# A change to a kernel

A Trainium2 kernel in Tile. Each change is traced through the code before it is run; then its result is given, and at the end why.

## The inputs

From the reference program:

~~~python
D_MODEL = 1024
BATCH = 1
SEQ = 256
DEPTH = 1
SSM_WIDTH = D_MODEL
SSM_GROUP = 16
SSM_GROUPS = SSM_WIDTH // SSM_GROUP
SSM_STATE = 64
SSM_CHUNK = 128
DT_MIN = 1e-3
DT_MAX = 1e-1
HEAD_DIM = 64
HEADS_PER_GROUP = D_MODEL // 128
DILATED_GROUPS = ((128, 1), (512, 4), (2048, 16))
N_DIL = len(DILATED_GROUPS)
ATTN_WIDTH = HEADS_PER_GROUP * HEAD_DIM
QKV_WIDTH = N_DIL * ATTN_WIDTH
ROPE_DIM = HEAD_DIM // 4
ROPE_THETA = 500000.0
Q_BLOCK = 128
NEG_INF = -1e30
EPS = 1e-6
SPLITS = (SSM_WIDTH, SSM_WIDTH, QKV_WIDTH, QKV_WIDTH, QKV_WIDTH, ATTN_WIDTH, D_MODEL, D_MODEL)
IN_WIDTH = sum(SPLITS)
HG_HEADS = 4
HG_DK = 128
HG_DV = 128
HG_WIDTH = HG_HEADS * HG_DK
HG_CHUNK = 64
DA_HEADS = 4
DA_HEAD = 64
DA_VDIM = 2 * DA_HEAD
DA_QK_WIDTH = DA_HEADS * 2 * DA_HEAD
DA_WIDTH = DA_HEADS * DA_VDIM
ROPE_THETA_2 = 10000.0
N_GROUPS = 4
EXPERTS_PER_GROUP = 8
N_EXPERTS = N_GROUPS * EXPERTS_PER_GROUP
TOP_K = 2
D_FF_EXPERT = 512
MOE_BLOCK = 128
def setup_inputs(seed=0):
    out = dict(first_inputs(seed))
    for name, value in second_inputs(seed + 1).items():
        if name != "x":
            out[name + "_2"] = value
    return out
def setup_inputs(seed=0):
    import zlib
    import numpy as np
    out = dict(_drawn_inputs(seed))
    spreads = {}
    factors = {'norm_w': 3.113,
     'lam_re': 200.0,
     'lam_im': 2.731,
     'b_re': 2.885,
     'b_im': 4.164,
     'c_im': 2.961,
     'q_norm_w': 3.795,
     'k_norm_w': 4.434,
     'hg_out_norm_2': 28.88,
     'da_k_norm_2': 15.481,
     'da_out_norm_2': 107.351,
     'b_router_group_2': 29.112,
     'b_router_expert_2': 31.856,
     'norm_mix_2': 2.956,
     'da_q_norm_2': 4.734,
     'norm_moe_2': 7.776}
    for name, (base, spread) in spreads.items():
        noise = np.random.default_rng([zlib.crc32(name.encode()), seed]).standard_normal(out[name].shape)
        drawn = base * np.exp(spread * noise) if base else spread * noise
        out[name] = __import__('jax').numpy.asarray(drawn.astype(out[name].dtype))
    for name, factor in factors.items():
        out[name] = (out[name] * factor).astype(out[name].dtype)
    return out
~~~

## The kernel

This version passes the check below. Parts that the changes do not touch are left out, as marked.

~~~python
import math
from collections import deque
import numpy as np
import concourse.bass as bass
import concourse.tile as tile
from concourse import mybir
F32 = mybir.dt.float32
F32R = mybir.dt.float32r
I32 = mybir.dt.int32
AF = mybir.ActivationFunctionType
ALU = mybir.AluOpType
AX = mybir.AxisListType.X
PSUM = bass.MemoryType.PSUM
T = 256
DM = 1024
# ... lines 16 to 35 left out
C_KEEP = _columns(C_OFF, [("ident", 128), ("iota", 256), ("rev", 8), ("tok", 2)])
# ... lines 37 to 75 left out
class Heap:
# ... lines 77 to 85 left out
    def alloc(self, *shape, must=True, top=False, low=False):
        size = int(np.prod(shape))
        nu = -(-size // self.UNIT)
        if self.minor is not None and nu <= 4:
            b = self.minor.alloc(*shape, must=False)
            if b is not None:
                return b
        step = 8 if nu >= 8 else self.step
        best = None
        aligned = (top or low) and nu >= 16
        starts = range((self.n - nu) % 16 if aligned else 0, self.n - nu + 1, 16 if aligned else step)
        for s in starts:
            if any(self.used[s:s + nu]):
                continue
            key = -s if top else s if low else (s + nu > self.soft, max(self.freed[s:s + nu]), s)
            if best is None or key < best[0]:
                best = (key, s)
        if best is None:
            if must:
                raise RuntimeError(f"heap full: {size} of {sum(not u for u in self.used) * self.UNIT} free")
            return None
        s = best[1]
        for i in range(s, s + nu):
            self.used[i] = True
        self.peak = max(self.peak, sum(self.used))
        return Buf(self, s, nu, shape, size)
# ... lines 112 to 115 left out
class Slots:
# ... lines 117 to 133 left out
    def alloc(self, *shape, must=True, top=False, low=False, dt=F32R):
        size = int(np.prod(shape))
        nu = -(-size // Heap.UNIT)
        best = None
        for i, (o, n) in enumerate(zip(self.first, self.sizes)):
            if self.dt[i] != dt and any(self.used[o:o + n]):
                continue
            for s in range(o, o + n - nu + 1, min(nu, 8)):
                if any(self.used[s:s + nu]):
                    continue
                key = (0 if low else self.dt[i] != dt, 0 if low else max(self.freed[s:s + nu]), s)
                if best is None or key < best[0]:
                    best = (key, i, s)
        if best is None:
            if must:
                raise RuntimeError(f"slots full: {size}")
            return None
        _, i, s = best
        self.make(i, dt)
        for u in range(s, s + nu):
            self.used[u] = True
        self.peak = max(self.peak, sum(self.used))
        return Buf(self, s, nu, shape, size)
# ... lines 157 to 176 left out
    def free(self):
        h = self.heap
        h.clock += 1
        for i in range(self.s, self.s + self.nu):
            assert h.used[i]
            h.used[i] = False
            h.freed[i] = h.clock
# ... lines 184 to 195 left out
class Kernel:
    def __init__(self, tc, I, out, dbg=None, cap=CAP, stop=None):
        self.tc, self.nc, self.I, self.out, self.dbg, self.cap, self.stop = tc, tc.nc, I, out, dbg, cap, stop
        nc = self.nc
        self.V, self.A, self.G, self.PE = nc.vector, nc.scalar, nc.gpsimd, nc.tensor
# ... lines 201 to 204 left out
        (eng or self.V).tensor_tensor(out=out, in0=a, in1=b, op=op)
    def mul(self, out, a, b, eng=None):
        self.tt(out, a, b, ALU.mult, eng)
    def add(self, out, a, b, eng=None):
        self.tt(out, a, b, ALU.add, eng)
    def sub(self, out, a, b, eng=None):
        self.tt(out, a, b, ALU.subtract, eng)
    def ts(self, out, a, s1, op0, s2=None, op1=None, eng=None):
        kw = dict(op1=op1) if op1 is not None else {}
        (eng or self.V).tensor_scalar(out=out, in0=a, scalar1=s1, scalar2=s2, op0=op0, **kw)
    def stt(self, out, a, s, b, op0, op1):
        self.V.scalar_tensor_tensor(out=out, in0=a, scalar=s, in1=b, op0=op0, op1=op1)
    def act(self, out, a, func, **kw):
        self.A.activation(out, a, func, **kw)
    def small(self, *shape, name="sm"):
        return self.ring.take(*shape)
    def psum(self, kind, *shape):
        n = int(np.prod(shape))
        t = self.pp.tile([128, n], F32, name=kind, tag=kind)
        return shaped(t, shape)
# ... lines 225 to 244 left out
    def exp_small(self, out, x):
        n = x.shape[1]
        xc = self.small(n, name="exc")
        self.ts(xc, x, 88.0, ALU.min, -87.0, ALU.max)
        k = self.small(n, name="exk")
        self.ts(k, xc, 1.4426950408889634, ALU.mult, MAGIC, ALU.add)
        self.ts(k, k, -MAGIC, ALU.add)
        r = self.small(n, name="exr")
        self.stt(r, k, -LN2_1, xc, ALU.mult, ALU.add)
        self.stt(r, k, -LN2_2, r, ALU.mult, ALU.add)
        p = self.small(n, name="exp")
        self.ts(p, r, 1.0 / 40320, ALU.mult)
        for c in (5040.0, 720.0, 120.0, 24.0, 6.0, 2.0, 1.0):
            self.stt(p, p, 1.0 / c, r, ALU.add, ALU.mult)
        e = self.small(n, name="exe")
        self.ts(e.bitcast(I32), k, 127.0, ALU.add, 8388608.0, ALU.mult)
        self.stt(out, p, 1.0, e, ALU.add, ALU.mult)
    def sincos(self, cos, sin, x):
        n = x.shape[1]
        k = self.small(n, name="sck")
        self.ts(k, x, INV2PI, ALU.mult, MAGIC, ALU.add)
        self.ts(k, k, -MAGIC, ALU.add)
        r = self.small(n, name="scr")
        self.stt(r, k, -TWO_PI_1, x, ALU.mult, ALU.add)
        self.stt(r, k, -TWO_PI_2, r, ALU.mult, ALU.add)
        self.stt(r, k, -TWO_PI_3, r, ALU.mult, ALU.add)
        self.ts(r, r, PI_IN, ALU.min, -PI_IN, ALU.max)
        self.act(sin, r, AF.Sin)
        a = self.small(n, name="sca")
        self.stt(a, r, -1.0, r, ALU.mult, ALU.min)
# ... lines 275 to 277 left out
    def cmul(self, ore, oim, ar, ai, br, bi, t, eng=None, imneg=False):
# ... lines 279 to 281 left out
        self.sub(ore, t1, t2, eng)
        self.mul(t1, ar, bi, eng)
        self.mul(t2, ai, br, eng)
        self.add(oim, t1, t2, eng)
    def stream(self, order):
# ... lines 287 to 307 stand in the diff
        self.lo_n = getattr(self, "lo_n", 0) + 1
        return self.G if (self.lo_n * self.pool_num) % self.pool_den < self.pool_num else self.V
    def next_weights(self, key):
        while not self.ready:
            if not self.loaded:
                self.pull_load()
            self.pull_split()
        k2, hi, lo = self.ready.popleft()
        assert k2 == key, (k2, key)
        return hi, lo
    def advance(self):
        for _ in range(2):
            while len(self.loaded) < self.depth_load and self.wq:
                self.pull_load()
            while len(self.ready) < self.depth_split and self.loaded:
                self.pull_split()
    def prefetch(self):
        self.pf_due += self.pf_rate
        if not self.wq and self.WR not in self.mheaps:
            self.mheaps.append(self.WR)
        while self.pf_due >= 1:
            if len(self.mw) >= self.pf_limit:
                self.pf_due = 1.0
# ... lines 331 to 351 stand in the diff
            if h == 0 and k == 8:
                self.side_run()
        self.prefetch()
        evac(ps)
        self.side_run()
    def run_mid(self, n):
        while self.mid and n:
            self.mid.pop(0)()
            n -= 1
    def side_add(self, gen, rate):
        self.side.append([gen, rate, 0.0])
    def side_run(self, part=0.5):
        for s in list(self.side):
            s[2] += s[1] * part
            while s[2] > 0:
# ... lines 367 to 371 left out
                if n is None:
                    break
                s[2] -= n
    def side_drain(self, gen):
        for s in list(self.side):
            if s[0] is gen:
                for _ in gen:
                    pass
                self.side.remove(s)
    def raw_T(self, x, c, wcol, hi, lo):
        ps = self.psum("s", 2, 2, 128)
        for j in range(2):
            kk = 2 * c + j
            for tb in range(2):
                self.PE.transpose(ps[:, j, tb], x[:, tb, kk * 128:(kk + 1) * 128], self.ident)
        for j in range(2):
            kk = 2 * c + j
            w, p = wcol[:, kk:kk + 1], ps[:, j].rearrange("p a b -> p (a b)")
            self.act(hi[:, kk], p, AF.Copy, scale=w)
            self.stt(lo[:, kk], p, w, hi[:, kk].bitcast(F32), ALU.mult, ALU.subtract)
    def token_scale(self, ss, name):
        ms = self.small(2, name="ms")
# ... lines 394 to 399 stand in the diff
        ps = self.psum("s", 256)
        self.PE.matmul(ps, self.con("ones"), d.ap.rearrange("p a b -> p (a b)"), start=True, stop=True)
        d.free()
        self.rows = self.FS.alloc(256)
        self.act(self.rows.ap, ps, AF.Copy)
    def scaled(self, out, ps):
        self.mul(out, ps, bc(self.rows.ap, 1, 2))
    def scaled_tok(self, out, ps):
        for tb in range(2):
            self.act(out[:, tb], ps[:, tb], AF.Copy, scale=self.rstd[:, tb:tb + 1])
    def silu2(self, out, ps):
        t = self.E.alloc(2, 256)
        self.scaled(out, ps)
        self.act(t.ap, out, AF.Tanh, scale=0.5)
        self.stt(out, t.ap, 1.0, out, ALU.add, ALU.mult)
        t.free()
    def tanh_half(self, out, ps):
        self.scaled(out, ps)
        self.act(out, out, AF.Tanh, scale=0.5)
    def split(self, hi, lo, x):
        self.act(hi, x, AF.Copy)
        self.sub(lo, x, hi.bitcast(F32))
    def ssm_tables(self):
        p, s = self.par, self.small
# ... lines 424 to 504 left out
        F = self.F
# ... lines 506 to 514 left out
    def ssm(self, u2, uT):
        tb, V, G, PE = self.tabs, self.V, self.G, self.PE
        F = self.F
        for B in range(4):
# ... lines 519 to 523 left out
            w1, o1, o2 = (shaped(x.ap.rearrange("p a b -> p (a b)"), (8, 8, 8)) for x in (tp, tc_, ts_))
# ... lines 525 to 634 left out
            for bl in range(2):
# ... lines 636 to 643 left out
                for d in range(4):
                    PE.matmul(py[:, d * 64:], self.bd[:, bl, d], uT[:, blk, :256 - 64 * d], start=False, stop=d == 3,
                              skip_group_check=True)
                yy = F.alloc(256)
                self.stt(yy.ap, uT[:, blk], self.par("d_skip")[:, blk:blk + 1], py, ALU.mult, ALU.add)
                sq = F.alloc(256)
# ... lines 650 to 675 left out
    def head_prep(self, which, raw, sqs):
        F, V, PE = self.F, self.V, self.PE
# ... lines 678 to 684 left out
        for tb in range(2):
# ... lines 686 to 713 left out
    def attention(self, qT, kT, v, zz, a):
        F, V, PE = self.F, self.V, self.PE
# ... lines 716 to 766 left out
    def run(self):
        tc = self.tc
        with tc.tile_pool(name="keep", bufs=1) as self.keepp:
# ... lines 770 to 777 left out
            self.WR = Slots(self.keepp, "WR", (4, 8, 8, 8, 8), (F32, F32) + (F32R,) * 3)
            self.O = Slots(self.keepp, "O", (1,), (F32R,))
# ... lines 780 to 795 left out
            def tile(shape, dt, name, tag):
                return pp.tile(shape, dt, name=name, tag=tag, bufs=bufs[tag])
        self.pp = P
    def con(self, name):
        o, n = C_OFF[name]
        return self.cst[:, o:o + n] if o < C_KEEP else self.cst2[:, o - C_KEEP:o - C_KEEP + n]
    def par(self, name):
        o, n = P_OFF[name]
        return self.prm[:, o:o + n] if o < P_KEEP else self.prm2[:, o - P_KEEP:o - P_KEEP + n]
    def setup(self):
        nc, I = self.nc, self.I
        self.side, self.mid = [], []
# ... lines 808 to 812 left out
        self.ring = Ring(self.keepp.tile([128, RING_COLS], F32, name="ring"), RING_COLS)
        self.cst = self.keepp.tile([128, C_KEEP], F32, name="cst")
        self.prm = self.keepp.tile([128, P_KEEP], F32, name="prm")
        self.cst2, self.prm2 = self.K.alloc(NC_CONST - C_KEEP), self.K.alloc(NC_PAR - P_KEEP)
        self.K.sq = self.K.alloc(128)
        sq = Ring(self.K.sq.ap, 128)
        self.sq = {n: sq.take(w) for n, w in (("q", 48), ("k", 48), ("dq", 16), ("dk", 16))}
# ... lines 820 to 828 stand in the diff
    def first_block(self):
        nc, I, F, R = self.nc, self.I, self.F, self.R
        V, A, G, PE = self.V, self.A, self.G, self.PE
        win = I["w_in"]
        order = []
# ... lines 834 to 836 left out
        for key, c in seq1:
            order.append((key, win[c], 8))
        for key, n, k in (("ao", 4, 4), ("glu", 4, 8), ("so", 4, 8), ("wo", 4, 8)):
            order += [(key, I["w_" + key][c], k) for c in range(n)]
        for key, n, c0 in (("hf", 2, 2), ("hq", 2, 0), ("hi", 2, 4), ("hog", 2, 6), ("dq", 2, 8), ("dk", 2, 10),
                           ("dv", 2, 12), ("gh", 4, 14), ("gd", 4, 18)):
            order += [(key, I["w_in_2"][c0 + c], 8) for c in range(n)]
# ... lines 844 to 865 stand in the diff
                def g(ps):
                    self.scaled(dst[:, 2 * c:2 * c + 2], ps)
                return g
# ... lines 869 to 876 stand in the diff
                    pass
        u2 = F.alloc(16, 2, 64)
        us = self.u_dram.rearrange("(i q g p) (s c) -> q s p i g c", q=2, g=2, p=16, s=4)
        with nc.allow_non_contiguous_dma(reason="256-byte rows"):
            for q in range(2):
# ... lines 882 to 885 left out
        self.show("uT", uT.ap)
        self.g_hi, self.g_lo = R.alloc(8, 256), R.alloc(8, 256)
        ssm = self.ssm(u2, uT)
        self.side_add(ssm, SIDE[0])
        def heads(c, raw, sq):
            def g(ps):
                self.scaled_tok(raw[:, 2 * c:2 * c + 2].rearrange("p m t d -> p t m d"),
                                ps.rearrange("p t (m d) -> p t m d", m=2))
                t = self.E.alloc(2, 2, 128)
                self.act(t.ap, raw[:, 2 * c:2 * c + 2], AF.Square)
                V.tensor_reduce(out=shaped(sq, (12, 2, 2))[:, 2 * c:2 * c + 2], in_=t.ap.rearrange("p m t (h d) -> p m t h d", d=64),
# ... lines 897 to 902 left out
        for which in "kq":
            raw = F.alloc(12, 2, 128)
            sq = self.sq[which]
            for c in range(6):
                self.dense(which, hT[0], hT[1], heads(c, raw, sq), token_major=True)
            preps.append(self.head_prep(which, raw.ap, sq))
            self.side_add(preps[-1], SIDE[1])
            trans[which] = raw
        v = F.alloc(2, 24, 64)
        self.amask = F.alloc(1024)
        nc.sync.dma_start(self.amask.ap, I["amask"])
        for c in range(6):
            def ev(ps, c=c):
                self.scaled_tok(v[:, :, c * 4:c * 4 + 4], shaped_ps(ps))
            self.dense("v", hT[0], hT[1], ev, token_major=True)
# ... lines 918 to 958 left out
        for c in range(4):
            def ev(ps, c=c):
                w = slice(2 * c, 2 * c + 2)
                self.stt(ra[:, w], ra[:, w], 1.0, ps, ALU.add, ALU.mult)
# ... lines 963 to 968 left out
        for c in range(4):
            def ev(ps, c=c):
                w = slice(2 * c, 2 * c + 2)
                t, y = self.E.alloc(2, 256), self.E.alloc(2, 256)
                self.act(t.ap, ps, AF.Tanh, scale=0.25)
                self.add(y.ap, self.g_hi[:, w].bitcast(F32), self.g_lo[:, w].bitcast(F32))
                self.stt(t.ap, t.ap, 1.0, y.ap, ALU.add, ALU.mult)
                self.mul(t.ap, t.ap, zs[:, w])
                self.split(s_hi[:, w], s_lo[:, w], t.ap)
                t.free()
                y.free()
# ... lines 980 to 984 left out
        for c in range(4):
            def ev(ps, c=c):
                w = slice(2 * c, 2 * c + 2)
                self.stt(rs[:, w], rs[:, w], 1.0, ps, ALU.add, ALU.mult)
                t = self.E.alloc(2, 256)
                nat = t.ap.rearrange("p b (c s) -> p b s c", s=4)
                for b in range(2):
                    self.stt(nat[:, b], ra[:, 2 * c + b].rearrange("p (s c) -> p s c", s=4), 4.0,
                             rs[:, 2 * c + b].rearrange("p (s c) -> p s c", s=4), ALU.mult, ALU.add)
                self.split(m_hi[:, w], m_lo[:, w], t.ap)
                t.free()
# ... lines 996 to 1000 left out
        for c in range(4):
            def ev(ps, c=c):
                self.residual(xn, ss8, c, 0.0625)(ps)
                self.mid.append(lambda: self.raw_T(xn, c, self.par("norm_mix"), *self.hT2))
# ... lines 1005 to 1018 left out
    def hgrn(self, hq, kf, v, hog, o_hi, o_lo):
        F, V, PE, G = self.F, self.V, self.PE, self.G
# ... lines 1021 to 1028 left out
        V.tensor_tensor_scan(out=bf, data0=rf, data1=bf, initial=0.0, op0=ALU.mult, op1=ALU.add)
# ... lines 1030 to 1036 left out
        self.act(kr.ap, qr.ap, AF.Exp, scale=-1.0)
# ... lines 1038 to 1045 left out
        self.act(ke.ap, ke.ap, AF.Exp, scale=-1.0)
# ... lines 1047 to 1053 left out
        ps = self.psum("s", 4, 2, 64)
# ... lines 1055 to 1100 left out
    def head_norm(self, o, w, mult, o_hi, o_lo):
        F = self.F
        sq = F.alloc(4, 256)
        pns = []
        for hh in range(0, 4, 2):
            sl = slice(hh, hh + 2)
# ... lines 1107 to 1112 left out
        self.act(sq.ap, sq.ap, AF.Exp, scale=-0.5)
        yield 1.0
        for hh in range(0, 4, 2):
            sl = slice(hh, hh + 2)
# ... lines 1117 to 1131 left out
        self.V.tensor_reduce(out=s, in_=t, axis=AX, op=ALU.add)
# ... lines 1133 to 1151 left out
    def da_prep(self, raw, sqs, tab):
        F, PE = self.F, self.PE
# ... lines 1154 to 1159 left out
        for tb in range(2):
# ... lines 1161 to 1180 left out
    def da(self, q, k, v, o_hi, o_lo):
        F, V, PE = self.F, self.V, self.PE
# ... lines 1183 to 1186 left out
        def scores(u):
# ... lines 1188 to 1192 left out
            for m in range(2):
# ... lines 1194 to 1198 left out
                self.act(s[:, m, :n], s[:, m, :n], AF.Exp, scale=-1.0, bias=zm[:, 0, m:m + 1],
                         accum_out=zm[:, 1, m:m + 1])
# ... lines 1201 to 1215 left out
        def values(u):
            h, qb = u
            if h not in po:
                po[h] = self.psum("o", 2, 128)
# ... lines 1220 to 1222 left out
            if qb:
                self.act(o[:, h], po.pop(h).rearrange("p a b -> p (a b)"), AF.Copy)
# ... lines 1225 to 1236 left out
    def second_block(self):
        nc, I, F, R = self.nc, self.I, self.F, self.R
        V, A, G, PE = self.V, self.A, self.G, self.PE
        self.pool_num, self.pool_den = 1, 2
        self.F.soft = self.F.n - 16 * PF[0]
        self.pf_limit, self.pf_rate = PF[0], PFR[0]
        self.da_setup()
        lb = shaped(self.par("hg_lb"), (2, 4))
        e = self.small(2, 4, name="lbe")
        mx = self.small(4, name="lbm")
        self.tt(mx, lb[:, 0], lb[:, 1], ALU.max)
        for i in range(2):
            self.sub(e[:, i], lb[:, i], mx)
        e2 = self.small(8, name="lbe2")
        self.exp_small(e2, e.rearrange("p a b -> p (a b)"))
        half = self.keepp.tile([128, 4], F32, name="half")
        nhalf = self.keepp.tile([128, 4], F32, name="nhalf")
        self.add(half, e2[:, 0:4], e2[:, 4:8])
        V.reciprocal(half, half)
        self.mul(half, half, e2[:, 0:4])
        self.ts(half, half, -0.5, ALU.mult, 0.5, ALU.add)
        self.ts(nhalf, half, -1.0, ALU.mult)
        hT = self.hT2
        def scale():
# ... lines 1261 to 1266 stand in the diff
            def ev(ps, c=c):
                t = self.E.alloc(2, 256)
                self.tanh_half(t.ap, ps)
                for j in range(2):
                    h = 2 * c + j
                    self.ts(kf[:, h], t[:, j], nhalf[:, h:h + 1], ALU.mult, half[:, h:h + 1], ALU.add)
                t.free()
            self.dense("hf", hT[0], hT[1], ev)
        hq = F.alloc(4, 256)
        for c in range(2):
            def ev(ps, c=c):
                self.scaled(hq[:, 2 * c:2 * c + 2], ps)
            self.dense("hq", hT[0], hT[1], ev)
        hv = F.alloc(2, 512)
        for c in range(2):
            def ev(ps, c=c):
                self.scaled_tok(hv[:, :, c * 256:c * 256 + 256], ps)
            self.dense("hi", hT[0], hT[1], ev, token_major=True)
        hog = F.alloc(4, 256)
        hg_hi, hg_lo = R.alloc(4, 256), R.alloc(4, 256)
        hg = self.hgrn(hq, kf, hv, hog, hg_hi, hg_lo)
        for c in range(2):
            def ev(ps, c=c):
                self.silu2(hog[:, 2 * c:2 * c + 2], ps)
            self.dense("hog", hT[0], hT[1], ev)
        self.side_add(hg, SIDE[3])
        qk, preps = {}, []
        for key in ("dq", "dk"):
            raw = F.alloc(4, 2, 128)
            sq = self.sq[key]
            for c in range(2):
                def ev(ps, c=c):
                    self.scaled_tok(raw[:, 2 * c:2 * c + 2].rearrange("p h t d -> p t h d"),
                                    ps.rearrange("p t (h d) -> p t h d", h=2))
                    t = self.E.alloc(2, 2, 128)
                    self.act(t.ap, raw[:, 2 * c:2 * c + 2], AF.Square)
                    V.tensor_reduce(out=shaped(sq, (4, 2, 2))[:, 2 * c:2 * c + 2],
                                    in_=t.ap.rearrange("p h t (m d) -> p h t m d", d=64), axis=AX, op=ALU.add)
                    t.free()
                self.dense(key, hT[0], hT[1], ev, token_major=True)
            preps.append(self.da_prep(raw, sq, "da_qn" if key == "dq" else "da_kn"))
# ... lines 1308 to 1310 left out
        for c in range(2):
            def ev(ps, c=c):
                self.scaled_tok(dv[:, :, c * 256:c * 256 + 256], ps)
# ... lines 1314 to 1321 left out
        for key in ("gh", "gd"):
            gates[key] = F.alloc(8, 256)
            for c in range(4):
                def ev(ps, c=c, g=gates[key]):
                    self.tanh_half(g[:, 2 * c:2 * c + 2], ps)
# ... lines 1327 to 1332 left out
        for c in range(4):
            def ev(ps, c=c):
                w = slice(2 * c, 2 * c + 2)
                g = gates["gh"]
                self.stt(g[:, w], g[:, w], 1.0, ps, ALU.add, ALU.mult)
# ... lines 1338 to 1343 left out
        for c in range(4):
            def ev(ps, c=c):
                w = slice(2 * c, 2 * c + 2)
                t = self.E.alloc(2, 256)
                self.stt(t.ap, gates["gd"][:, w], 1.0, ps, ALU.add, ALU.mult)
                self.stt(t.ap, t.ap, 2.0, gates["gh"][:, w], ALU.mult, ALU.add)
                self.split(m_hi[:, w], m_lo[:, w], t.ap)
                t.free()
# ... lines 1352 to 1354 left out
        x2 = self.x1
# ... lines 1356 to 1368 left out
        def routed(c, tbs):
            n = len(tbs)
            xT = self.E.alloc(2, n, 128)
            def turn():
# ... lines 1373 to 1377 left out
                for j in range(2):
                    kk = 2 * c + j
                    self.act(xT[:, j], pt[:, j], AF.Copy, scale=self.par("norm_moe")[:, kk:kk + 1])
            def logits():
                for j in range(2):
                    kk = 2 * c + j
                    for i, tb in enumerate(tbs):
                        PE.matmul(pl[:, tb], xT[:, j, i], wr[:, kk], start=kk == 0 and tb == 0, stop=kk == 7,
                                  skip_group_check=True)
                xT.free()
            return turn, logits
        for c in range(3):
            def ev(ps, c=c):
                self.residual(x2, ss8, c, 0.25)(ps)
                self.mid += routed(c, (0, 1))
            self.dense("wo2", m_hi, m_lo, ev, token_major=True)
        part = self.small(2)
        V.tensor_reduce(out=part, in_=shaped(ss8, (2, 4))[:, :, 0:3], axis=AX, op=ALU.add)
# ... lines 1396 to 1404 left out
        for tb in range(2):
            ps = self.psum("d", 2, 256)[:, 0]
            one = slice(tb, tb + 1)
# ... lines 1408 to 1416 left out
            sq, ms = self.small(1), self.small(1)
# ... lines 1418 to 1436 left out
        for _ in range(WARM[1]):
            PE.matmul(self.psum("s", 384), self.ident, self.cst[:, :384], start=True, stop=True)
        wr.free()
        self.x2 = x2
        self.show("x2", x2.ap)
    def moe_stream(self):
        I = self.I
# ... lines 1444 to 1451 left out
        for c in range(4):
            for g in range(2):
                src = I["w2"][2 * p + g][:, :, :, c * 256:c * 256 + 256]
# ... lines 1455 to 1457 left out
        for _ in range(2):
            self.first.append(self.mq[2])
            del self.mq[2]
    def moe_load(self, n=1000, mq=None, heaps=None):
        mq = self.mq if mq is None else mq
        while mq and n:
            key, src, shape = mq[0]
# ... lines 1465 to 1479 left out
    def route(self, lg):
        V, PE = self.V, self.PE
# ... lines 1482 to 1537 left out
        G = self.G
        eg, zs, gw = s(2, 4), s(2, 2), s(2)
        self.sub(eg, gl, bc(gm, 2, 4), G)
        self.act(eg, eg, AF.Exp)
        self.add(zs, eg[:, :, 0:2], eg[:, :, 2:4], G)
        self.add(gw, zs[:, :, 0], zs[:, :, 1], G)
        V.reciprocal(gw, gw)
        d, w1, w2 = s(2, 4), s(2, 4), s(2, 4)
        self.sub(d, m2, m1, G)
        self.act(d, d, AF.Exp)
        self.ts(w1, d, 1.0, ALU.add, eng=G)
        V.reciprocal(w1, w1)
        self.mul(w1, w1, gh, G)
        self.mul(gw, gw, self.rstd2, G)
        self.mul(gw, gw, self.rstd2, G)
        self.ts(gw, gw, 0.5, ALU.mult, eng=G)
        self.mul(w1, w1, bc(gw, 2, 4), G)
        self.mul(w2, w1, d, G)
        tw = shaped(k.tile([128, 68], F32, name="tw"), (2, 34))
        G.tensor_copy(tw[:, :, 0], self.con("tok"))
        self.ts(tw[:, :, 1], self.rstd2, 0.5, ALU.mult, eng=G)
        self.mul(h1, h1, bc(w1, 3, 8), G)
        self.mul(h2, h2, bc(w2, 3, 8), G)
        self.add(tw[:, :, 2:34].rearrange("p t (g e) -> p t g e", g=4), h1, h2, G)
# ... lines 1562 to 1567 left out
    def expert_pair(self, xg, w, info, add, pre=None, mid=None, parts=2):
        F, PE = self.F, self.PE
        hs = []
        for name in ("w1", "w3"):
            ph = self.psum("h", 512)
            for kk in range(8):
                if pre and name == "w1" and kk % 4 == 0:
                    pre(kk)
                for g in range(2):
                    PE.matmul(ph[g * 64:g * 64 + 64], xg[:, kk, g * 64:g * 64 + 64],
                              w(name, kk // 4, g)[:, kk % 4], start=kk == 0, stop=kk == 7)
# ... lines 1579 to 1585 stand in the diff
        self.mul(t.ap, t.ap, hs[1])
        pt = self.psum("r", 4, 128)
        for kk in range(4):
            PE.transpose(pt[:, kk], t[:, kk * 128:kk * 128 + 128], self.ident)
# ... lines 1590 to 1597 stand in the diff
            if parts == 2:
                order = [(c, 2 * h + i) for h in range(2) for c in range(2) for i in range(2)]
            else:
                order = [(c, kk) for c in range(2) for kk in range(4)]
            for c, kk in order:
                for g in range(2):
                    if parts == 2:
                        rhs = w("w2", kk // 2, g)[:, kk % 2, c * n:c * n + n]
                    else:
                        rhs = w("w2", first + c, g)[:, kk // 2, kk % 2]
                    PE.matmul(pys[c][g * 64:g * 64 + 64], hT[:, kk, g * 64:g * 64 + 64], rhs, start=kk == 0, stop=kk == 3)
                if parts == 2 and c and kk % 2:
                    w("w2", kk // 2, None)
            for c in range(2):
                y = [self.Y.alloc(n, low=True) for _ in range(2)]
                self.act(y[0].ap, pys[c], AF.Copy, scale=ws)
                self.stt(y[1].ap, pys[c], ws, y[0].ap.bitcast(F32), ALU.mult, ALU.subtract)
                add(slice((first + c) * n, (first + c) * n + n), oht, y)
# ... lines 1616 to 1622 stand in the diff
            ps = self.psum(tag, n, 128)
            for j in range(n):
                sl = slice((h + j) * 128, (h + j + 1) * 128)
                for tb in range(2):
                    self.PE.matmul(ps[:, j], x[:, tb, sl], oh[:, tb], start=tb == 0, stop=tb == 1)
            for j in range(n):
                w = self.par("norm_moe")[:, h + j:h + j + 1]
                if (h // n) % 2:
                    self.ts(dst[:, h + j], ps[:, j], w, ALU.mult)
                else:
                    self.act(dst[:, h + j], ps[:, j], AF.Copy, scale=w)
    def slots(self, ps, w_a, w_b, oht):
        tr, ws = self.small(2), self.small(1)
# ... lines 1636 to 1638 left out
        self.ts(oht, self.con("iota"), tr[:, 0:1], ALU.is_equal)
        return tr[:, 1:2], ws, oht
    def moe(self, pp):
        nc, I, F, R = self.nc, self.I, self.F, self.R
        V, A, G, PE = self.V, self.A, self.G, self.PE
        bufs = {"h": 2, "r": 2, "acc": 4}
        class P:
            @staticmethod
            def tile(shape, dt, name, tag):
                return pp.tile(shape, dt, name=name, tag=tag, bufs=bufs[tag])
        self.pp = P
        x2 = self.x2
        y0 = self.WR.alloc(4, 256, low=True)
        self.Y = Heap(y0.ap.rearrange("p a b -> p (a b)"))
        self.F.minor = None
# ... lines 1654 to 1666 left out
        xg = self.F0.alloc(8, 128)
        tw = None
        def scatter(p):
            def add(cols, oht, y):
                a = slice(cols.start % 512, (cols.stop - 1) % 512 + 1)
                for tb in range(2):
                    for i in range(2):
                        PE.matmul(acc[tb][cols.start // 512][:, a], oht[:, tb * 128:tb * 128 + 128], y[i].ap,
                                  start=p == 0 and i == 0, stop=p == npair - 1 and i == 1, skip_group_check=True)
                if p == npair - 1:
                    nonlocal o
                    o = o or F.alloc(2, DM)
                    for tb in range(2):
                        self.add(o[:, tb, cols], x2[:, tb, cols], acc[tb][cols.start // 512][:, a])
                    nc.sync.dma_start(od[:, :, cols], o[:, :, cols])
            return add
        def pick(p):
            oh = self.S.alloc(2, 2, 64)
            for tb in range(2):
                self.tt(oh[:, tb], iview, bc(r1[:, tb, 2 * p:2 * p + 2], 2, 64), ALU.is_equal)
            if cap < 64:
                V.memset(oh[:, :, :, cap:], 0.0)
            oh2 = oh.ap.rearrange("p t g n -> p t (g n)")
# ... lines 1690 to 1703 stand in the diff
                if tw is None:
                    tw = next(route)
                    self.show("tw", tw)
                    next(route)
                oh, oh2 = picked
                ps = self.psum("r", 34)
                for tb in range(2):
                    PE.matmul(ps, oh2[:, tb], tw[:, tb], start=tb == 0, stop=tb == 1)
# ... lines 1712 to 1722 stand in the diff
                        self.mw.pop((p, name, h, g_)).free()
                    self.moe_load()
                    return None
                return self.mw[p, name, h, g]
            self.expert_pair(xg, w, info, scatter(p), None if p else pre, mid, 2 if p < npair - 1 else 4)
            oht.free()
        for x in list(self.mw.values()):
            x.free()
        return o, x2, tw, r1
    def moe_rest(self, o, x2, tw, r1):
        nc, tc, I, F, R = self.nc, self.tc, self.I, self.F, self.R
        V, PE = self.V, self.PE
        npair, cap = NE // 2, self.cap
        od = self.out.rearrange("(b p) d -> p b d", p=128)
        rounds = -(-(T - cap) // 64)
        tab = nc.dram_tensor("slot_scratch", [npair, 128, 2, 6], F32, kind="Internal").ap()
        most = nc.values_load(self.most[0:1, 0:1], min_val=0, max_val=T)
        with tc.If(most > cap):
# ... lines 1741 to 1748 left out
            bigs = [F.alloc(2, 2, 2048) for _ in range(2)]
            xg = F.alloc(8, 128)
            sl = F.alloc(2, 6)
            oh, oht = F.alloc(2, 128), self.O.alloc(256)
            for r in range(rounds):
                with tc.For_i(0, npair, 1) as p:
                    nc.sync.dma_start(sl.ap.rearrange("p t n -> p (t n)"),
                                      tab[bass.ds(p, 1)].rearrange("q p t n -> p (q t n)"))
                    lim = self.small(2, 2)
                    self.ts(lim, sl[:, :, 4:6], -float(cap + 64 * r), ALU.add)
# ... lines 1759 to 1761 left out
                    self.gather(x2, oh, xg)
                    ps = self.psum("r", 4)
                    for tb in range(2):
                        PE.matmul(ps, oh[:, tb], sl[:, tb, 0:4], start=tb == 0, stop=tb == 1)
                    info = self.slots(ps, 2, 3, oht.ap)
                    seen = {}
                    def w(name, h, g):
                        if g is None:
                            return None
                        if name not in seen:
                            big = bigs[name == "w3"]
                            src = I[name][bass.ds(p * 2, 2)]
                            for h_ in range(2):
                                nc.sync.dma_start(big[:, :, h_], src[:, h_].rearrange("e p a n -> p e (a n)"))
# ... lines 1776 to 1778 left out
                    def add(cols, oht_, y):
                        for tb in range(2):
                            pa = self.psum("acc", 512)
                            for i in range(2):
                                PE.matmul(pa, oht_[:, tb * 128:tb * 128 + 128], y[i].ap, start=i == 0, stop=i == 1)
                            self.add(o[:, tb, cols], o[:, tb, cols], pa)
# ... lines 1785 to 1796 stand in the diff
    def chunks(w):
        k, n = w.shape
        return np.ascontiguousarray(w.reshape(k // 128, 128, n // 256, 256).transpose(2, 1, 0, 3))
    def cols(v):
        return np.asarray(v).reshape(-1, 128).T
    def rep(v):
        v = np.asarray(v).reshape(1, -1)
        return np.broadcast_to(v, (128, v.shape[1]))
# ... lines 1805 to 1811 stand in the diff
        A[name] = chunks(f[key][0])
    for name, key in (("w1", "w1_2"), ("w3", "w3_2"), ("w2", "w2_2")):
        w = f[key][0]
        e, k, n = w.shape
        A[name] = np.ascontiguousarray(w.reshape(e, 2, k // 256, 128, n).transpose(0, 1, 3, 2, 4))
    A["cst"], A["amask"] = constants()
# ... lines 1818 to 1821 left out
    put("norm_w", cols(f["norm_w"][0]))
    put("norm_mix", cols(f["norm_mix_2"][0]))
    put("d_skip", cols(f["d_skip"][0]))
    put("qn_cm", np.concatenate([f["q_norm_w"][0].T] * 2, 0))
    put("kn_cm", np.concatenate([f["k_norm_w"][0].T] * 2, 0))
    put("hg_lb", f["hg_lb_2"].reshape(2, 4, 128).transpose(2, 0, 1).reshape(128, 8))
# ... lines 1828 to 1836 left out
    def pairs(v):
        v = np.asarray(v)
        return v.reshape((32, 128) + v.shape[2:]).swapaxes(0, 1)
# ... lines 1840 to 1842 left out
    A["prm"] = prm
    sprm = [pairs(v).reshape(128, 4, 1, 8, 16) for v in (f["b_re"][0], f["b_im"][0], f["c_re"][0].transpose(0, 2, 1),
                                                         f["c_im"][0].transpose(0, 2, 1))]
    A["sprm"] = np.ascontiguousarray(np.concatenate(sprm, 2).swapaxes(0, 1))
    rt = np.concatenate([f["w_router_group_2"][0], f["w_router_expert_2"][0]], 1)
    A["router"] = np.ascontiguousarray(rt.reshape(8, 128, 36).transpose(1, 0, 2))
    return A
def kernel(**inputs):
    import concourse.bacc as bacc
    from concourse.bass_utils import run_bass_kernel_spmd
    A = lay(inputs)
    nc = bacc.Bacc("TRN2", target_bir_lowering=False, num_devices=1)
    I = {k: nc.dram_tensor(f"in_{k}_dram", a.shape, mybir.dt.from_np(a.dtype), kind="ExternalInput").ap()
# ... lines 1856 to 1861 left out
~~~

## The check

Each version is built for the chip and then run in the instruction-level simulator with its race detector on. The run must end, and the outputs must be finite and agree with the reference within bounds. A version can fail by a data race, a semaphore race, a deadlock, NaN or inf, wrong values, a read of memory that it has not written, or a refusal by the build. The simulator fills memory that was never written with NaN and refuses most reads of bytes that still belong to an earlier tile. Tile gives a tile its slot at its first write; tiles of one tag take their slots in the order in which the code first writes them, while other ready work may be reordered; a deadlock over slots is found when the kernel is built.

## Change 1, to the kernel above

~~~diff
--- before.py
+++ after.py
@@ -287,21 +287,32 @@
         self.wq = deque((key, src[:, h:h + 4]) for key, src, k in order for h in range(0, k, 4))
         self.loaded = deque()
         self.ready = deque()
-    def pull_load(self):
+    def pull_load(self, between=None):
         if not self.wq:
             return
         key, src = self.wq.popleft()
         w = self.WR.alloc(4, 256, dt=F32)
-        self.nc.sync.dma_start(w.ap, src)
+        if between is None:
+            self.nc.sync.dma_start(w.ap, src)
+        else:
+            for i in range(0, 4, 2):
+                between(i)
+                self.nc.sync.dma_start(w[:, i:i + 2], src[:, i:i + 2])
         self.loaded.append((key, w))
-    def pull_split(self):
+    def pull_split(self, before=None):
         if not self.loaded:
             return
         key, w = self.loaded.popleft()
         hi = self.WR.alloc(4, 256)
         lo = self.WR.alloc(4, 256)
-        self.act(hi.ap, w.ap, AF.Copy)
-        self.sub(lo.ap, w.ap, hi.ap.bitcast(F32), self.lo_engine())
+        if before is None:
+            self.act(hi.ap, w.ap, AF.Copy)
+            self.sub(lo.ap, w.ap, hi.ap.bitcast(F32), self.lo_engine())
+        else:
+            for i in range(0, 4, 2):
+                before(i)
+                self.act(hi[:, i:i + 2], w[:, i:i + 2], AF.Copy)
+                self.sub(lo[:, i:i + 2], w[:, i:i + 2], hi[:, i:i + 2].bitcast(F32))
         w.free()
         self.ready.append((key, hi, lo))
     def lo_engine(self):
@@ -331,21 +342,24 @@
                 return
             self.pf_due -= 1
             self.moe_load(1)
-    def dense(self, key, x_hi, x_lo, evac, token_major=False, k=8):
+    def dense(self, key, x_hi, x_lo, evac, token_major=False, k=8, rows_first=False):
         ps = self.psum("d", 2, 256)
         for h in range(0, k, 4):
             hi, lo = self.next_weights(key)
-            for j in range(2):
+            order = [(j, kk) for j in range(2) for kk in range(4)]
+            if rows_first:
+                order = [(j, kk) for kk in range(4) for j in range(2)]
+            for i, (j, kk) in enumerate(order):
                 sl = slice(j * 128, (j + 1) * 128)
-                for kk in range(4):
-                    for n, (w, x) in enumerate(((hi, x_hi), (hi, x_lo), (lo, x_hi))):
-                        if token_major:
-                            lhsT, rhs = x[:, h + kk, sl], w[:, kk, :]
-                        else:
-                            lhsT, rhs = w[:, kk, sl], x[:, h + kk, :]
-                        self.PE.matmul(ps[:, j], lhsT, rhs, start=h == 0 and j == 0 and kk == 0 and n == 0,
-                                       stop=h == k - 4 and kk == 3 and n == 2, skip_group_check=True)
-                self.run_mid(1)
+                for n, (w, x) in enumerate(((hi, x_hi), (hi, x_lo), (lo, x_hi))):
+                    if token_major:
+                        lhsT, rhs = x[:, h + kk, sl], w[:, kk, :]
+                    else:
+                        lhsT, rhs = w[:, kk, sl], x[:, h + kk, :]
+                    self.PE.matmul(ps[:, j], lhsT, rhs, start=h == 0 and i == 0 and n == 0,
+                                   stop=h == k - 4 and kk == 3 and n == 2, skip_group_check=True)
+                if i % 4 == 3:
+                    self.run_mid(1)
             hi.free()
             lo.free()
             self.advance()
@@ -394,6 +408,7 @@
         self.ts(ms, ss, 1.0 / DM, ALU.mult, EPS, ALU.add)
         self.rstd = self.keepp.tile([128, 2], F32, name="rstd" + name)
         self.rsqrt(self.rstd, ms)
+    def token_rows(self):
         d = self.E.alloc(2, 128)
         for tb in range(2):
             self.ts(d[:, tb], self.ident, self.rstd[:, tb:tb + 1], ALU.mult)
@@ -820,9 +835,6 @@
         self.epsb = self.keepp.tile([128, 1], F32, name="epsb")
         self.V.memset(self.epsb, EPS)
         self.act(self.small(1), self.epsb, AF.Tanh)
-        self.x0 = self.F.alloc(2, DM)
-        nc.sync.dma_start(self.x0[:, :, :512], I["x_prm"][:, :, :512])
-        nc.sync.dma_start(self.cst[:, :128], I["cst"][:, :128])
         nc.sync.dma_start(self.prm, I["prm"][:, :P_KEEP])
         self.ident = self.con("ident")
         self.u_dram = nc.dram_tensor("u_scratch", [DM, T], F32, kind="Internal").ap()
@@ -844,22 +856,48 @@
         for key, n, k in (("bh", 4, 4), ("bd", 4, 4), ("wo2", 4, 8)):
             order += [(key, I["w_" + key][c], k) for c in range(n)]
         self.stream(order)
+        xT, sq = F.alloc(8, 256), F.alloc(8, 256)
+        hT = R.alloc(8, 256), R.alloc(8, 256)
+        zero = F.alloc(512)
+        V.memset(zero.ap, 0.0)
+        for _ in range(START):
+            PE.matmul(self.psum("s", 512), zero[:, :128], zero.ap, start=True, stop=True)
+        zero.free()
+        def fetch(h):
+            return lambda i: nc.sync.dma_start(xT[:, 4 * h + i:4 * h + i + 2], I["x_T"][:, 4 * h + i:4 * h + i + 2])
+        def raw(h):
+            def f(i):
+                for kk in range(4 * h + i, 4 * h + i + 2):
+                    w = self.par("norm_w")[:, kk:kk + 1]
+                    self.act(hT[0][:, kk], xT[:, kk], AF.Copy, scale=w)
+                    self.stt(hT[1][:, kk], xT[:, kk], w, hT[0][:, kk].bitcast(F32), ALU.mult, ALU.subtract)
+                c = slice(4 * h + i, 4 * h + i + 2)
+                self.mul(sq[:, c], xT[:, c], xT[:, c], G)
+            return f
+        for h in range(2):
+            self.pull_load(fetch(h))
+        nc.sync.dma_start(self.cst[:, :128], I["cst"][:, :128])
         self.pull_load()
-        nc.sync.dma_start(self.x0[:, :, 512:], I["x_prm"][:, :, 512:])
+        self.pull_split(raw(0))
         self.pull_load()
         nc.sync.dma_start(self.prm2.ap, I["prm"][:, P_KEEP:])
         nc.sync.dma_start(self.cst2.ap, I["cst"][:, C_KEEP:])
         nc.sync.dma_start(self.cst[:, 128:], I["cst"][:, 128:C_KEEP])
-        hT = R.alloc(8, 256), R.alloc(8, 256)
-        for c in range(4):
-            self.raw_T(self.x0, c, self.par("norm_w"), hT[0], hT[1])
-        ss = self.small(2, name="ss")
-        for tb in range(2):
-            self.act(self.x0[:, tb], self.x0[:, tb], AF.Square, accum_out=ss[:, tb:tb + 1])
-        self.token_scale(ss, "0")
-        self.x0.free()
+        self.pull_split(raw(1))
+        for w in (4, 2):
+            self.add(sq[:, 0:w], sq[:, 0:w], sq[:, w:2 * w], G)
+        one = self.keepp.tile([128, 1], F32, name="one")
+        V.memset(one, 1.0)
+        ss = self.psum("o", 2)
+        def norm():
+            for tb in range(2):
+                for kk in range(2):
+                    PE.matmul(ss[:, tb:tb + 1], sq[:, kk, tb * 128:tb * 128 + 128], one, start=tb == 0 and kk == 0, stop=kk == 1,
+                              skip_group_check=True)
+            self.token_scale(ss, "0")
+        xT.free()
+        sq.free()
         self.show("hT", hT[0].ap.bitcast(F32))
-        self.advance()
         uT = F.alloc(8, 256)
         def evac_to(dst):
             def f(c):
@@ -869,8 +907,15 @@
             return f
         ud = self.u_dram.rearrange("(b p) t -> p b t", p=128)
         for c in range(4):
-            self.dense("u", hT[0], hT[1], evac_to(uT)(c))
-            nc.sync.dma_start(ud[:, 2 * c:2 * c + 2], uT[:, 2 * c:2 * c + 2])
+            ev = evac_to(uT)(c)
+            def evac(ps, c=c, ev=ev):
+                ev(ps)
+                nc.sync.dma_start(ud[:, 2 * c:2 * c + 2], uT[:, 2 * c:2 * c + 2])
+            if c:
+                self.dense("u", hT[0], hT[1], evac)
+            else:
+                self.dense("u", hT[0], hT[1], lambda ps: self.mid.extend(
+                    [norm, lambda: None, self.token_rows, lambda: evac(ps)]), rows_first=True)
             if c == 1:
                 self.rope_tables()
                 for _ in self.ssm_tables():
@@ -1261,6 +1306,7 @@
             ss = self.small(2, name="ss")
             V.tensor_reduce(out=ss, in_=shaped(self.ss8, (2, 4)), axis=AX, op=ALU.add)
             self.token_scale(ss, "1")
+            self.token_rows()
         self.mid.append(scale)
         kf = F.alloc(4, 256)
         for c in range(2):
@@ -1579,7 +1625,11 @@
                 if kk % 4 == 3:
                     w(name, kk // 4, None)
             hs.append(ph)
+            if mid and name == "w1":
+                mid(0)
         rs, ws, oht = info()
+        if mid:
+            mid(1)
         t = self.S.alloc(512)
         self.act(t.ap, hs[0], AF.Tanh, scale=rs)
         self.stt(t.ap, t.ap, 1.0, hs[0], ALU.add, ALU.mult)
@@ -1590,8 +1640,6 @@
         t.free()
         hT = self.S.alloc(4, 128)
         self.act(hT.ap, pt, AF.Copy)
-        if mid:
-            mid(0)
         n = DM // parts
         for first in range(0, parts, 2):
             pys = [self.psum("r", n) for _ in range(2)]
@@ -1616,7 +1664,7 @@
                 for x in y:
                     x.free()
         if mid:
-            mid(1)
+            mid(2)
         hT.free()
     def gather(self, x, oh, dst, tag="r", n=4, start=0, stop=8):
         for h in range(start, stop, n):
@@ -1690,14 +1738,14 @@
             return oh, oh2
         def pre(kk):
             nonlocal acc
-            self.gather(x2, picked[1], xg, "acc", 2, kk, kk + 4)
+            self.gather(x2, coming[1], xg, "acc", 2, kk, kk + 4)
             if kk:
                 acc = [[self.psum("acc", 512) for _ in range(2)] for _ in range(2)]
         acc = None
-        picked = pick(0)
+        coming = pick(0)
         for p in range(npair):
             self.moe_load()
-            oht = None
+            oht, picked = None, coming
             def info():
                 nonlocal tw, oht
                 oht = self.O.alloc(256)
@@ -1712,11 +1760,12 @@
                 oh.free()
                 return self.slots(ps, 2 + 2 * p, 3 + 2 * p, oht.ap)
             def mid(i):
-                nonlocal picked
+                nonlocal coming
                 if p + 1 < npair:
                     if i == 0:
-                        picked = pick(p + 1)
-                    self.gather(x2, picked[1], xg, start=4 * i, stop=4 * i + 4)
+                        coming = pick(p + 1)
+                    else:
+                        self.gather(x2, coming[1], xg, start=4 * i - 4, stop=4 * i)
             def w(name, h, g):
                 if g is None:
                     for g_ in range(2):
@@ -1785,12 +1834,13 @@
                     self.expert_pair(xg, w, lambda: info, add)
             for tb in range(2):
                 nc.sync.dma_start(od[:, tb], o[:, tb])
+START = 3
 WARM = (2, 7)
 SIDE = (5.6, 2.5, 3.0, 3.5, 3.0, 3.0)
 PF = (5, 6, 9, 20)
 PFR = (0.4, 0.5, 0.6, 1.0)
 HEAPS = (("F", 108), ("E", 6), ("FS", 12), ("K", 8))
-RING_COLS = 440
+RING_COLS = 432
 def lay(inputs):
     f = {k: np.asarray(v) for k, v in inputs.items()}
     A = {}
@@ -1805,7 +1855,7 @@
     x = f["x"][0]
     A["x"] = np.ascontiguousarray(x)
     xp = x.reshape(64, 4, DM).transpose(1, 0, 2).reshape(2, 128, DM)
-    A["x_prm"] = np.ascontiguousarray(xp.transpose(1, 0, 2))
+    A["x_T"] = np.ascontiguousarray(xp.reshape(T, 8, 128).transpose(2, 1, 0))
     A["pos"] = np.ascontiguousarray(f["positions"][0].reshape(64, 4).T.reshape(2, 128).T)
     for name, key in (("w_in", "w_in"), ("w_glu", "w_glu"), ("w_ao", "w_attn_out"), ("w_so", "w_ssm_out"), ("w_wo", "w_o"),
                       ("w_in_2", "w_in_2"), ("w_bh", "w_branch_hg_2"), ("w_bd", "w_branch_da_2"), ("w_wo2", "w_out_2")):
~~~

### Trace

1. The diff, hunk by hunk.
 - `pull_load`/`pull_split`: optional half-by-half DMA and split, on WR slots.
 - `dense`: `rows_first` order, `run_mid` every fourth pair; tag "d".
 - `token_scale`: its row half becomes `token_rows` (E, FS, tag "s").
 - `setup`: x0 and its DMAs go, and the ident load moves.
 - `first_block` start: xT, sq, zero in F; START matmuls (tag "s"); `raw` fills hT; Pool squares; `norm` uses tag "o".
 - The "u" loop: the evacuation of c = 0 goes into `self.mid`; this touches uT and u_scratch.
 - `second_block`: calls `token_rows` after `token_scale`.
 - `expert_pair`, `pre`, `info`, `mid`: `pick` comes earlier and `coming` is kept apart from `picked`.
 - Constants START and RING_COLS; the host array x_T.

2. Loads. Is every quarter of w written? `for i in range(0, 4, 2)` gives i = 0 and 2, so `w[:, 0:2]` and `w[:, 2:4]` are written, and `fetch(h)` writes xT 4h+0..1 and 4h+2..3. With h = 0 and 1 all eight chunks of xT land. `pull_split(raw(0))` pops the first load and reads xT 0..3; `raw(1)` reads 4..7. Every byte has a writer earlier in program order, from which Tile makes the waits. That closes.

3. WR count. Three loads precede the first split. In units of one 4x256 block the F32 slots (4, 8) hold three, if the sizes are units of 256. The split takes two F32R blocks and frees an F32 one; the fourth load takes that. The second split takes two more. The six F32R blocks suffice under that reading of the sizes.

4. `dense` order. With `rows_first` the order is (0,0),(1,0),(0,1)... The start flag sits at h = 0, i = 0, n = 0 only. Does column half j = 1 begin on stale data? The Trainium skill's PSUM page says that a first matmul clears the bits of the whole 2 KiB bank over the quadrants written, so the first j = 1 matmul, with clear bits, overwrites. ps is 512 fp32, one bank. In the default order i = 3 and i = 7 are the ends of j = 0 and j = 1, so `run_mid` falls as before. Closed.

5. `norm`. The Pool adds fold `sq[:, 4:8]` onto 0:4, then 2:4 onto 0:2; two chunks remain. The matmuls take lhsT [128,128] fp32 and rhs [128,1] fp32, both SBUF, to PSUM columns tb = 0 and 1. Start is set once; tb = 1 finds clear bits and overwrites. VectorE reads ss from PSUM in `token_scale`, which is legal. Pool touches only SBUF. Host side: `xp.reshape(T, 8, 128).transpose(2, 1, 0)` gives [partition, chunk, token] in the same permuted token order that raw_T made.

6. `sq.free()` runs before `norm` is emitted. Can another buffer be written there in between? Only uT is allocated in the printed lines, and its writes come from evacuations, which are emitted after `norm`. `prefetch` runs in c = 0; its starting rate stands in left-out lines. Nothing printed writes sq early.

7. The "u" loop, by trips. For c = 0: `ev` writes uT[:, 0:2], and `evac` is defined with defaults c = 0 and that ev. The call is `self.dense("u", hT[0], hT[1], lambda ps: self.mid.extend([norm, lambda: None, self.token_rows, lambda: evac(ps)]), rows_first=True)`. At the end of dense c = 0 the outer lambda runs, with ps bound to the first "d" tile. The inner `lambda: evac(ps)` is stored but not called, and the mid list holds four entries.

8. Trip c = 1. Before dense is called, `ev = evac_to(uT)(c)` and `def evac(ps, c=c, ev=ev)` run again. Which `evac` does the stored lambda call? The name is a free variable of the lambda, with no default argument; it is a cell of `first_block`, read at call time. The cell now holds the function with c = 1. The defaults `c=c, ev=ev` protect the inside of each `evac`, not the name in the lambda.

9. Dense c = 1 runs four `run_mid(1)`: h = 0, i = 3 gives `norm`; h = 0, i = 7 the empty entry; h = 1, i = 3 `token_rows`; h = 1, i = 7 `evac(ps)`. That last call scales the first tile's ps into `dst[:, 2:4]` and DMAs it to `ud[:, 2:4]`. Then dense's own `evac(ps)` writes the second tile into the same uT[:, 2:4] and `ud[:, 2:4]`. Trips 2 and 3 write 4:6 and 6:8. No call of the c = 0 function is left, so uT[:, 0:2] and u_scratch rows 0..255 are never written.

10. Who reads them? `us = self.u_dram.rearrange("(i q g p) (s c) -> ...")` covers all 1024 rows, and the following loop loads u2. `uT[:, blk, ...]` in `ssm` is a matmul operand for the blocks, and `uT[:, blk]` enters the `stt` with `d_skip`. Is the area of uT stale finite data? `Heap.alloc` ranks by `max(self.freed...)`, so never-freed units come before those of xT, sq and zero; where they land depends on left-out state. The DRAM scratch is Internal, is written only through `ud` in the printed lines, and has no other writer for rows 0..255. The u2 load therefore fetches unwritten bytes whatever uT holds.

11. Evacuation PSUM. The c = 0 ps is held into c = 1, so two "d" tiles live together; it is read before c = 2 writes its tile. The number of "d" buffers stands in left-out lines.

12. MoE. `oht, picked = None, coming` fixes the pair's one-hot before `mid(0)` replaces `coming`; `info` reads `picked` and frees it. `mid(1)` gathers chunks 0..3 and `mid(2)` chunks 4..7, both emitted after the w1 and w3 matmuls that read xg. `pre` reads coming[1] at p = 0 before `mid(0)` changes it. This closes, apart from S space, whose size is not printed. `scale` in the second block calls `token_rows` right after, which matches the old joined function.

13. Weighing. The late-bound `evac` is certain on every schedule: a quarter of the u projection is never stored. The first consumer is the DMA of u_scratch into u2 (or a matmul on uT[:, 0:2]), a read of memory that was never written. NaN in the output would be the further consequence, and mere wrong values are less likely since the scratch holds no earlier data. The forecast is a failure by an unwritten read.

Verdict before the run: it reads memory that it has not written, or goes out of bounds (chance of passing: 3 in 100).

### Result

The version produced NaN or inf.

~~~text
NonfiniteError: u_scratch has 4096 nan elements, 25%
~~~

## Trying a fix

Steps 8 and 9 found this fault: the stored `lambda: evac(ps)` calls the c = 1 function. The message's 25% of `u_scratch` is the quarter that c = 0 owed, `ud[:, 0:2]`. The outer lambda must bind its own `evac` when it is made.

~~~diff
--- before.py
+++ after.py
@@ -915,5 +915,5 @@
                 self.dense("u", hT[0], hT[1], evac)
             else:
-                self.dense("u", hT[0], hT[1], lambda ps: self.mid.extend(
+                self.dense("u", hT[0], hT[1], lambda ps, evac=evac: self.mid.extend(
                     [norm, lambda: None, self.token_rows, lambda: evac(ps)]), rows_first=True)
             if c == 1:
~~~

The default is evaluated in trip c = 0, so the inner lambda closes over that function and `uT[:, 0:2]` with `ud[:, 0:2]` gets written once. No tile or buffer is added, and the deferred call stays ahead of the c = 1 evacuation. What remains is a second fault that NaN hid, in the early `pick` or the shorter `RING_COLS`; the build and the run reaching a numeric comparison make that less likely. Chance of passing: 85 in 100.

The patched version passed the check.

The run confirms that binding `evac` removes the NaN; the patched version was not run on a chip. The patch cures the fault and gives up nothing of the change. The try's "25% of `u_scratch`" is loose: 4096 is 25% of 16384 elements, a part of the tensor, which has 1024 · 256 = 262144; the quarter that c = 0 owed is 65536 elements. The share still fits, since rows 0 to 255 are four of the 16 values of i in `us`, a quarter of any slice that takes every i; the lines of the load are left out. "reaching a numeric comparison" is unsupported: the message reports non-finite elements only. Hunks were not tested singly.

## Why change 1 failed

The rule comes from the language: a free name in a Python closure is looked up when the closure is called, not when it is made. Before the change, `self.dense("u", hT[0], hT[1], evac_to(uT)(c))` passed the function itself, and `dense` called it in the same trip. On a chip, by the code, a quarter of the u projection would not be stored, so whatever the scratch held would be used.

The trace in hindsight. The cause was found, in step 8: "it is a cell of `first_block`, read at call time". Step 9 followed it correctly to the missing rows.

Step 13 has the mechanism right, and only the kind of report is off in its last words, "a failure by an unwritten read": the check reported NaN elements in `u_scratch`, because the simulator fills unwritten memory with NaN. The tensor that step 10 named is the one reported; the message does not name a load. Step 13 ranked NaN only as "the further consequence".

Steps 3, 6, 11 and 12 rested partly on left-out lines (slot sizes, prefetch rate, "d" buffers, S space). The patched version keeps all of that code, so those doubts did not fail it in the simulator.

To carry over. When a change stores a closure to be called later, in a later trip of a loop or after any other rebinding, check each free name inside it for rebinding before the call; defaults on the called function do not protect the name by which it is called.
